# A change to a kernel

A Trainium2 kernel in raw Bass. Each change is traced through the code before it is run; then its result is given, and at the end why.

## The inputs

From the reference program:

~~~python
D_MODEL = 1024
BATCH = 1
SEQ = 512
DEPTH = 2
CHUNK = 64
Q_BLOCK = 128
N_MIXERS = 2
ATTN_HEADS = 8
ATTN_HEAD_DIM = 64
ATTN_WIDTH = ATTN_HEADS * 2 * ATTN_HEAD_DIM
ROPE_DIM = ATTN_HEAD_DIM // 4
ROPE_THETA = 500000.0
CONV_WIDTH = 3
CONV_CH = D_MODEL
D_FF = -(-8 * D_MODEL // (3 * 256)) * 256
ALPHA = (2 * DEPTH) ** 0.25
BETA = (8 * DEPTH) ** -0.25
N_ATTN_LAYERS = (DEPTH + 1) // 2
N_CONV_LAYERS = DEPTH // 2
LN_EPS = 1e-5
NEG_INF = -1e30
DEPTH_2 = 1
N_HEADS_ATTN = 8
N_KV_HEADS = 2
HEAD_DIM_ATTN = 64
ATTN_GROUP = N_HEADS_ATTN // N_KV_HEADS
WINDOW = 128
ATTN_BLOCK = WINDOW
N_REL_BUCKETS = 32
REL_MAX_DISTANCE = 128
N_HEADS_MLSTM = 4
HEAD_DIM_MLSTM = 128
MLSTM_CHUNK = 64
CONV_WIDTH_2 = 5
ATTN_Q_W = N_HEADS_ATTN * HEAD_DIM_ATTN
ATTN_KV_W = N_KV_HEADS * HEAD_DIM_ATTN
MLSTM_W = N_HEADS_MLSTM * HEAD_DIM_MLSTM
MLSTM_GATE_W = 2 * 2 * N_HEADS_MLSTM
MERGE_W = 2 * D_MODEL
D_IN_PROJ = sum(IN_SPLITS)
N_GROUPS = 4
EXPERTS_PER_GROUP = 8
TOP_K_EXPERT = 2
def setup_inputs(seed=0):
    out = dict(first_inputs(seed))
    for name, value in second_inputs(seed + 1).items():
        if name != "x":
            out[name + "_2"] = value
    return out
def setup_inputs(seed=0):
    import zlib
    import numpy as np
    out = dict(_drawn_inputs(seed))
    spreads = {}
    factors = {'attn_lambda_q2': 5.712,
     'attn_subln_g': 2.909,
     'norm1_g_2': 3.376,
     'attn_q_gain_2': 6.664,
     'attn_k_gain_2': 7.375,
     'attn_sink_2': 8.0,
     'mlstm_conv_b_2': 18.733,
     'mlstm_out_gain_2': 4.933,
     'merge_b_2': 7.072,
     'norm2_g_2': 2.704,
     'b_router_group_2': 3.343,
     'b_router_expert_2': 3.149}
    for name, (base, spread) in spreads.items():
        noise = np.random.default_rng([zlib.crc32(name.encode()), seed]).standard_normal(out[name].shape)
        drawn = base * np.exp(spread * noise) if base else spread * noise
        out[name] = __import__('jax').numpy.asarray(drawn.astype(out[name].dtype))
    for name, factor in factors.items():
        out[name] = (out[name] * factor).astype(out[name].dtype)
    return out
~~~

## The kernel

This version passes the check below. Parts that the changes do not touch are left out, as marked.

~~~python
import math
from contextlib import ExitStack, contextmanager
import numpy as np
import concourse.bass as bass
from concourse import mybir
F32 = mybir.dt.float32
F32R = mybir.dt.float32r
I32 = mybir.dt.int32
U32 = mybir.dt.uint32
ALU = mybir.AluOpType
ACT = mybir.ActivationFunctionType
AX_X = mybir.AxisListType.X
P = 128
SEQ = 512
TILES = SEQ // P
D = 1024
DC = D // P
BANKF = 512
HEADS = 8
# ... lines 20 to 27 left out
RMS_EPS = 1e-6
LAM_INIT = 0.8 - 0.6 * math.exp(0.0)
NEG = -1e30
# ... lines 31 to 35 left out
MH = 4
TAPS = 5
PADT = TAPS // 2
QW, KVW, MW = 512, 128, 512
# ... lines 40 to 55 left out
HUGE = 3e38
RING = 4
# ... lines 58 to 72 left out
class Count:
    def __init__(self, sem):
        self.sem, self.start, self.n, self.first = sem, 0, 0, 0
    def add(self, k=1):
        self.n += k
        return self.now
    @property
    def now(self):
        return self.start + self.n
    def mod(self, m):
        return (self.first + self.n) % m
@contextmanager
def turns(eng, n, per):
    if isinstance(n, int) and n < 1:
        return
    first = {c: c.now for c in per}
    with eng.Fori(0, n) as i:
        for c, k in per.items():
            c.start, c.n, c.first = i * k + first[c], 0, first[c]
        yield i
        for c, k in per.items():
            assert c.n == k, (c.sem, c.n, k)
    for c, k in per.items():
        c.start, c.n, c.first = first[c] + n * k, 0, first[c] + n * k
# ... lines 97 to 103 left out
def build(nc, A, out):
    ctx = ExitStack()
    with ctx:
        base = (nc.sbuf_base + 63) // 64 * 64
        at = [base]
        def place(name, shape, dt, where=at):
            size = int(np.prod(shape[1:])) * 4
            t = nc.alloc_sbuf_tensor_at(name, shape, dt, offset=where[0])
            where[0] += (size + 31) // 32 * 32
            return t
        def sem(name):
            return ctx.enter_context(nc.semaphore(name))
        wraw = place("wraw", [P, RING, 2, BANKF], F32)
        whi = place("whi", [P, RING, 2, BANKF], F32R)
# ... lines 118 to 123 stand in the diff
        gb = place("gb", [P, 2, D], F32)
        ident = place("ident", [P, P], F32)
        stats = place("stats", [P, TILES, 2, 6], F32)
        mv = place("mv", [P, TILES, 2], F32)
        rstd = place("rstd", [P, TILES], F32)
        epsc = place("epsc", [P, 2], F32)
# ... lines 130 to 132 left out
        arena = at[0]
        aa = [arena]
# ... lines 135 to 151 left out
        assert at_free + 8192 <= nc.sbuf_usable_end
        af = [arena]
# ... lines 154 to 157 left out
        wo_at = (at_scr, at_free, arena, arena + 8192)
        wo_hi = [place(f"wo_hi{i}", [P, 2, BANKF], F32R, [wo_at[i]])[:, :, :] for i in range(RING)]
        wo_lo = [place(f"wo_lo{i}", [P, 2, BANKF], F32R, [wo_at[i] + 4096])[:, :, :] for i in range(RING)]
        ac = [arena]
# ... lines 162 to 167 left out
        ad = [arena]
        q2T = place("q2T", [P, HEADS // 2, SEQ], F32, ad)
        k2T = place("k2T", [P, KVH, SEQ], F32, ad)
        v2 = place("v2", [P, TILES, KVW], F32, ad)
        qkm = place("qkm", [P, 2 * MH, SEQ], F32, ad)
        vm = place("vm", [P, TILES * MH, P + 1], F32, ad)
        som = place("som", [P, TILES, MW], F32, ad)
        tail = ad[0]
        mgs = place("mgs", [P, 2 * DC, SEQ], F32, ad)
        ad[0] += 128
        negM = place("negM", [P, SEQ], F32, ad)
        acol = place("acol", [P, TILES, 68], F32, ad)
# ... lines 180 to 189 stand in the diff
        sq2 = place("sq2", [P, TILES, BANKF], F32, ag)
        ag = [tail]
        gwraw = place("gwraw", [P, DC, 16], F32, [tail + 16384])
        gwhi = place("gwhi", [P, DC, 4, 32], F32R, [tail + 16384 + 512])
        gwlo = place("gwlo", [P, DC, 4, 32], F32R, [tail + 16384 + 512 + 4096])
# ... lines 195 to 197 left out
        cpad = [place(f"cpad{m}", [P, MH, SEQ + 2 * PADT], F32, [tail + 16384 + m * 8256]) for m in range(2)]
        assert tail + 16384 + 2 * 8256 <= tail + 32768 + 128
        au = [arena]
        uhi = place("uhi", [P, DC, SEQ], F32R, au)
        ulo = place("ulo", [P, DC, SEQ], F32R, au)
        assert au[0] <= tail
# ... lines 204 to 207 left out
        ae = [arena]
# ... lines 209 to 213 left out
        assert ar[0] <= nc.sbuf_usable_end
        ae = [base]
# ... lines 216 to 220 left out
        assert ae[0] <= base + RING * 2 * BANKF * 4
        ae = [base + RING * 2 * BANKF * 4]
# ... lines 223 to 247 left out
        before = gb[:, 1, 384:512]
# ... lines 249 to 257 left out
        ps = ctx.enter_context(nc.psum_tensor("ps", [P, 8, BANKF], F32))
# ... lines 259 to 331 left out
        ya_hi = sem("ya_hi")
        ya_lo = sem("ya_lo")
# ... lines 334 to 336 left out
        st_full = sem("st_full")
        mrow_full = sem("mrow_full")
        wt_part = sem("wt_part")
        wt_ready = sem("wt_ready")
# ... lines 341 to 351 stand in the diff
        u_hi = sem("u_hi")
        u_lo = sem("u_lo")
        x2_stored = [sem(f"x2_stored{n}") for n in range(2)]
        route_in = sem("route_in")
# ... lines 356 to 378 left out
        out_done = sem("out_done")
        scr4 = scr[:, :, :].rearrange("p a (b n) -> p (a b) n", n=BANKF)
        def sc2(k, w):
            return scr[:, 0, (k % 2) * 512:(k % 2) * 512 + w]
# ... lines 383 to 388 stand in the diff
        wo = A["attn_w_o"][0].rearrange("(k p) n -> p k n", p=P)
        block = ctx.enter_context(nc.Block())
        @block.sync
        def _(sp):
# ... lines 393 to 400 left out
            def load(parts):
                j = pair[0]
                slot_free(j)
                for dst, src in parts(j % RING):
                    sp.dma_start(dst, src).then_inc(w_loaded[j % RING], 16)
# ... lines 406 to 439 left out
            def looped(n, parts):
                j0 = pair[0]
                with sp.Fori(0, n) as g:
                    for u in range(RING):
# ... lines 444 to 446 left out
                        for dst, src in parts(g, u, s):
                            sp.dma_start(dst, src).then_inc(w_loaded[s], 16)
# ... lines 449 to 488 left out
        def _(act):
            loads = [Count(w_loaded[s]) for s in range(RING)]
            hi, step = Count(w_hi), Count(act_step)
# ... lines 492 to 494 left out
            def split(cols=BANKF, dmas=1, behind=RING, dst=None):
                s = hi.mod(RING)
                act.wait_ge(w_loaded[s], loads[s].add(16 * dmas))
                if dst is None and hi.first + hi.n >= RING:
                    act.wait_ge(w_used, hi.now - (behind - 1))
                act.copy(whi[:, s, :, 0:cols] if dst is None else dst, wraw[:, s, :, 0:cols]).then_inc(w_hi, 1)
                hi.add()
# ... lines 502 to 507 left out
            def roots(t, kinds):
                for kind in kinds:
                    act.wait_ge(ms_ready, sd.now + 1)
                    act.activation(rstd[:, t:t + 1], mv[:, t, 1:2], ACT.Sqrt, bias=epsc[:, kind:kind + 1],
                                   scale=1.0 if kind == 0 else 1.0 / D).then_inc(sd_ready, 1)
# ... lines 513 to 524 left out
            act.dma_start(ident[:, :], A["c_ident"]).then_inc(const_in, 16)
# ... lines 526 to 545 left out
            act.activation(lams[:, 2:4], lams[:, 0:2], ACT.Exp).then_inc(lam_exp, 1)
# ... lines 547 to 551 left out
            for k in range(U1 + 4):
                if k < U1:
# ... lines 554 to 558 left out
                    for c in range(2):
                        act.activation(prob[:, u % 2, c, 0:nk], ps[:, 2 * (u % 2) + c, 0:nk], ACT.Exp,
                                       bias=nmax[:, u % 2, c:c + 1],
                                       accum_out=lsum[:, u % 2, c:c + 1]).then_inc(exp_done, 1)
                if 1 <= k <= U1:
# ... lines 564 to 568 left out
                    act.copy(attnT[:, u % 2, 0:nk], ps[:, 4 + u % 2, 0:nk]).then_inc(at_ready, 1)
                if k >= 4:
# ... lines 571 to 575 left out
                    act.activation(osq[:, :], otok[:, b, h * P:(h + 1) * P], ACT.Square,
                                   accum_out=oss[:, u:u + 1]).then_inc(o_sq, 1)
# ... lines 578 to 580 left out
            act.activation(orstd[:, :], oss[:, :], ACT.Sqrt).then_inc(osd_ready, 1)
            for b in range(TILES):
                act.wait_ge(on_turned, b + 1)
                act.activation(xhi[:, :, b * P:(b + 1) * P].rearrange("p (b c) n -> p b c n", b=2),
                               ps[:, 2 * b:2 * b + 2, :].rearrange("p b (c n) -> p b c n", c=4),
                               ACT.Identity, scale=gsub[:, 1:2]).then_inc(oh_ready, 1)
            used.add(24 + 8)
            free, kh = Count(acc_free), Count(k_hi)
# ... lines 589 to 594 left out
            def product_groups(n, dmas, cols, take, keep, next_split):
                per = {c: RING for c in (hi, used)} | {c: 1 for c in (free, kh, side)}
                per |= {c: 16 * dmas for c in loads}
                def body(g, following):
# ... lines 599 to 601 left out
                    act.wait_ge(acc_free, free.now)
# ... lines 603 to 605 left out
                    act.wait_ge(acc_free, free.add())
# ... lines 607 to 610 left out
            def ffn(next_split, kinds=(0,)):
# ... lines 612 to 616 left out
                first = hi.now - RING
                for _ in range(FC - 3 * RING):
                    split()
                for i in range(RING):
                    act.wait_ge(w_used, first + 2 * (i + 1))
# ... lines 622 to 646 left out
            act.dma_start(vecs[:, :], A["l_vecs"]).then_inc(vec_in, 16)
            act.dma_start(cut[:, :, :], A["c_cut"]).then_inc(vec_in, 16)
            n2s = Count(n2_sd)
            def root2(cols):
                act.wait_ge(n2_ms, n2s.now + 1)
                act.activation(ds2[:, 0:cols], ds2[:, 0:cols], ACT.Sqrt).then_inc(n2_sd, 1)
# ... lines 653 to 661 left out
            for d in range(2):
                f = slice(64 * d + 32, 64 * d + 36)
                act.wait_ge(gate_arg, d + 1)
                act.activation(rows[f, 1, :], rows[f, 1, :], ACT.Exp).then_inc(gate_exp, 1)
            for d in range(2):
                f = slice(64 * d + 32, 64 * d + 36)
                act.wait_ge(gate_exp, d + 1)
                act.activation(rows[f, 2, :], rows[f, 1, :], ACT.Ln, bias=1.0).then_inc(gate_ln, 1)
            act.wait_ge(vec_in, 32)
            used.add(4 * 3)
            first = used.now
            left = [4 * len(PARTS) - (RING - 1)]
            def side_kept(g):
                act.wait_ge(w_used, first + 4 * (g + 1))
                for b in range(4):
                    if g == OM:
                        ins = act.activation(som[:, b, :], ps[:, 4 + b, :], ACT.Sigmoid)
                    else:
                        n = 4 * (g - MG) + b
                        ins = act.activation(mgs[:, n, :], ps[:, 4 + b, :], ACT.Sigmoid, bias=vecs[:, V_MERGE + n:V_MERGE + n + 1])
                    ins.then_inc(bank_free, 1)
            def keep_probs(j):
                n, h = divmod(j, HEADS)
# ... lines 685 to 688 left out
                act.copy(pT2(j, w), ps[:, 2, 0:w]).then_inc(c2_keptT, 1)
            for k in range(U1 + 2):
# ... lines 691 to 694 left out
                if k < U1:
                    n, h = divmod(k, HEADS)
# ... lines 697 to 700 left out
                    act.activation(sc2(k, w), sc2(k, w), ACT.Exp, bias=nmax[:, 0, k % 2:k % 2 + 1],
                                   accum_out=lsum[:, 0, k % 2:k % 2 + 1]).then_inc(c2_exp, 1)
                    act.activation(lsum[:, 1, k % 2:k % 2 + 1], vecs[:, V_SINK + h:V_SINK + h + 1], ACT.Exp,
                                   bias=nmax[:, 0, k % 2:k % 2 + 1]).then_inc(c2_exp, 1)
                    for _ in range(1 if k == 0 else sum(c for _, _, c in STEPS[k - 1])):
                        if left[0]:
                            left[0] -= 1
                            split()
                if 10 <= k < 14:
                    for n in range(2 * (k - 10), 2 * (k - 10) + 2):
                        act.wait_ge(conv_done, n + 1)
                        act.activation(qkm[:, n, :], qkm[:, n, :], ACT.Silu, bias=vecs[:, V_CONVB + n:V_CONVB + n + 1]).then_inc(conv_silu, 1)
                if k >= 2 and k % HEADS == 1:
                    n = (k - 2) // HEADS
                    act.wait_ge(c2_out, k - 1)
                    act.copy(q2T[:, :, n * P:(n + 1) * P], ps[:, 3, :].rearrange("p (c n) -> p c n", n=P)).then_inc(ya_kept, 1)
# ... lines 717 to 742 stand in the diff
                act.wait_ge(u_sum, half + 1)
                act.copy(uhi[:, 4 * half:4 * half + 4, :], mgs[:, 4 * half:4 * half + 4, :]).then_inc(u_hi, 1)
            for _ in range(RING):
                split()
            act.dma_start(rwraw[:, :, :], A["l_router"].rearrange("(k p) n -> p k n", p=P)).then_inc(route_in, 16)
            act.dma_start(gb[:, 1, 256:648], A["c_route"]).then_inc(route_in, 16)
            act.dma_start(rbias, A["l_router_b"].partition_broadcast(P)).then_inc(route_in, 16)
            def split_and_store(t):
                xt_split(t)
                act.wait_ge(xn_ready, 32 + 2 * (t + 1))
                act.dma_start(x2d[t * P:(t + 1) * P, :], scr[:, t % 2, :]).then_inc(x2_stored[t % 2], 16)
            norm_tail(lambda: None, (1,), split_tile=split_and_store)
            act.wait_ge(e_arg, 1)
            act.activation(earg[:, :, :], earg[:, :, :], ACT.Exp).then_inc(e_exp, 1)
            act.wait_ge(routed, 1)
            more = act.value_load(be[0:1, UNITS:UNITS + 1], min_val=EXPERTS // 2 - 1, max_val=PAIRS - 1)
            def keep_tokens(n):
                act.wait_ge(xg_turned, n + 1)
                act.copy(mx[:, :, :].rearrange("p (b c) n -> p b (c n)", b=2), ps[:, 4:6, :]).then_inc(mx_ready, 1)
# ... lines 762 to 773 left out
        def _(pool):
            lo = Count(w_lo)
            def split(cols=BANKF, dst=None):
                s = lo.mod(RING)
                pool.wait_ge(w_hi, lo.now + 1)
                h, l = dst or (whi[:, s, :, 0:cols], wlo[:, s, :, 0:cols])
                pool.tensor_tensor(l, wraw[:, s, :, 0:cols], h.bitcast(F32), ALU.subtract).then_inc(w_lo, 1)
                lo.add()
            def extra_splits(his, los):
                for dst in zip(his, los):
                    split(dst=dst)
            def splits(n, cols=BANKF):
                with turns(pool, n // RING, {lo: RING}):
                    for _ in range(RING):
                        split(cols)
                for _ in range(n % RING):
                    split(cols)
            splits(6 * 4 + 4)
            extra_splits(wo_hi, wo_lo)
            splits(FC // 2 * 4 + FC - 2 * RING)
            extra_splits(down_hi, down_lo)
            splits(RING)
            splits(DC * 4, 3 * P)
            extra_splits(cout_hi, cout_lo)
            splits(RING)
            splits(FC // 2 * 4 + FC - 2 * RING)
            extra_splits(down_hi, down_lo)
            splits(RING)
            splits(4)
# ... lines 803 to 807 left out
            g4 = gwraw[:, :, :].rearrange("p k (q h) -> p k q h", h=4)
            pool.tensor_copy(gwhi[:, :, :, 0:4], g4).then_inc(pool_step, 1)
            pool.wait_ge(pool_step, 3)
            pool.tensor_tensor(gwlo[:, :, :, 0:4], g4, gwhi[:, :, :, 0:4].bitcast(F32), ALU.subtract).then_inc(gw_split, 1)
            splits(4, 2 * KVW)
# ... lines 813 to 822 stand in the diff
            pool.tensor_copy(rwhi[:, :, :], rwraw[:, :, :]).then_inc(pool_step, 1)
            pool.wait_ge(pool_step, 4)
            pool.tensor_tensor(rwlo[:, :, :], rwraw[:, :, :], rwhi[:, :, :].bitcast(F32), ALU.subtract).then_inc(rw_split, 1)
            pool.wait_ge(w_lo, lo.now)
# ... lines 827 to 838 left out
            def column(m, n):
# ... lines 840 to 843 left out
                pool.tensor_tensor(mark[:, :], ident[:, 0:1], ident[:, 0:1], ALU.mult).then_inc(idx_now, 1)
                steps.add()
            def gather(n):
# ... lines 847 to 849 left out
                pool.indirect_dma_start(xg[:, :], None, x2d[:, :], bass.IndirectOffsetOnAxis(ap=nowi[:, 0, 0:1], axis=0),
                                        bounds_check=last_token, oob_is_err=False).then_inc(xg_in, 16)
            def scatter(n):
                pool.wait_ge(y_kept, n + 2)
                column(1, n)
                pool.indirect_dma_start(y2d[:, :], bass.IndirectOffsetOnAxis(ap=nowi[:, 1, 0:1], axis=0), ybuf[:, :], None,
# ... lines 856 to 864 left out
        def _(dve):
            step = Count(dve_step)
            used, free, tfull = Count(w_used), Count(acc_free), Count(tile_full)
            ms, xn, xtlo = Count(ms_ready), Count(xn_ready), Count(xt_lo)
            gbs = Count(gb_in)
            def run(ins, count=step):
                ins.then_inc(count.sem, 1)
                dve.wait_ge(count.sem, count.add())
# ... lines 873 to 1078 left out
            s3 = sq2[:, :, :].rearrange("p t (h e) -> p (t h) e", e=DH2)
# ... lines 1080 to 1121 left out
            def conv(n):
# ... lines 1123 to 1126 left out
                for k in range(1, TAPS):
                    run(dve.scalar_tensor_tensor(y, cpad[m][:, c, k:k + SEQ], tap(k), y, ALU.mult, ALU.add), cv if k == TAPS - 1 else step)
            dve.wait_ge(w_used, used.add(4))
            for b in range(MH):
                run(dve.tensor_copy(cpad[0][:, b, PADT:PADT + SEQ], ps[:, b, :]), qmk)
            first = used.now
            mx2, pr2 = Count(c2_max), Count(c2_prob)
            dve.wait_ge(relb_in, 16 * HEADS)
            for k in range(U1):
                n, h = divmod(k, HEADS)
# ... lines 1137 to 1139 left out
                q = slice(k % 2, k % 2 + 1)
                if ENDED.get(k) == KM:
                    dve.wait_ge(w_used, first + 4)
                    for b in range(MH):
                        run(dve.tensor_copy(cpad[1][:, b, PADT:PADT + SEQ], ps[:, 4 + b, :]), bf)
                if ENDED.get(k) == VM:
                    dve.wait_ge(w_used, first + 8)
                    for b in range(TILES):
                        run(dve.tensor_copy(vm[:, MH * b:MH * (b + 1), 0:P], ps[:, 4 + b, :].rearrange("p (h e) -> p h e", e=P)), bf)
                    dve.wait_ge(cols_full, 1)
                    run(dve.tensor_copy(acol[:, :, :], ps[:, 4, 0:4 * 68].rearrange("p (t c) -> p t c", c=68)), ck)
# ... lines 1151 to 1154 left out
                run(dve.tensor_tensor_reduce(sc2(k, w), ps[:, k % 2, 0:w], relb[:, h, j0:j0 + w], 1.0,
                                             vecs[:, V_SINK + h:V_SINK + h + 1], ALU.add, ALU.max, ds2[:, 32 + k % 2:33 + k % 2]))
                run(dve.tensor_scalar(nmax[:, 0, q], ds2[:, 32 + k % 2:33 + k % 2], -1.0, None, ALU.mult), mx2)
                if k < 2:
                    gate_scan(k)
                elif k < 10:
                    conv(k - 2)
                dve.wait_ge(c2_exp, 2 * k + 2)
                run(dve.tensor_tensor(rsum[:, 0, q], lsum[:, 0, q], lsum[:, 1, q], ALU.add))
# ... lines 1164 to 1219 stand in the diff
                for g in (ga_, gm_):
                    par = free.mod(2)
                    dve.wait_ge(w_used, used.add(2))
                    run(dve.tensor_tensor(g, g, ps[:, 4 * par:4 * par + 4, :], ALU.mult), free)
                run(dve.tensor_tensor(ga_, ga_, gm_, ALU.add), us)
                dve.wait_ge(u_hi, half + 1)
                run(dve.tensor_tensor(ulo[:, 4 * half:4 * half + 4, :], ga_, uhi[:, 4 * half:4 * half + 4, :].bitcast(F32), ALU.subtract), ul)
            def add_half(t, a):
                c = slice(a * BANKF, (a + 1) * BANKF)
                h, x = hres[:, t, c], scr[:, t % 2, c]
# ... lines 1230 to 1245 left out
            tok4 = lambda v, n: v.unsqueeze(1).to_broadcast([P, TILES, n])
            run(dve.tensor_tensor(el[:, :, :], lg[:, :, 0:EXPERTS], tok4(rbias[:, 0:EXPERTS], EXPERTS), ALU.add))
            run(dve.tensor_tensor(gl[:, :, :], lg[:, :, EXPERTS:ROUTE], tok4(rbias[:, EXPERTS:ROUTE], GROUPS2), ALU.add))
            col = lambda v, n: v.unsqueeze(2).to_broadcast([P, TILES, n])
            R = lambda n: rs[:, n, 0, :]
            M1 = 1024.0
            def first_max(v, n, top, at, tmp, mask):
                run(dve.tensor_reduce(top, v, AX_X, ALU.max))
                run(dve.tensor_tensor(tmp, v, col(top, n), ALU.is_lt))
                run(dve.scalar_tensor_tensor(tmp, tmp, M1, tok4(iota[:, 0:n], n), ALU.mult, ALU.add))
                run(dve.tensor_reduce(at, tmp, AX_X, ALU.min))
                run(dve.tensor_tensor(mask, tok4(iota[:, 0:n], n), col(at, n), ALU.is_equal))
# ... lines 1258 to 1352 left out
            for t in range(TILES):
                dve.wait_ge(y_in[t], 32)
                for k in range(TOP):
                    run(dve.scalar_tensor_tensor(hres[:, t, :], wexp[2 * t + k][:, 0:D],
                                                 wk[:, k, t:t + 1], hres[:, t, :], ALU.mult, ALU.add), xn if k else step)
        @block.tensor
        def _(pe):
            pair = Count(w_used)
            xt = Count(xt_full)
            free, klo, xlow, xnr = Count(acc_free), Count(k_lo), Count(xt_lo), Count(xn_ready)
            def pair_ready(ahead=0):
                pe.wait_ge(w_lo, pair.now + 1 + ahead)
            def three(dst, ahi, alo, bhi, blo, start, stop):
                pe.matmul(dst, ahi, bhi, start=start, stop=False)
                pe.matmul(dst, ahi, blo, start=False, stop=False)
                return pe.matmul(dst, alo, bhi, start=False, stop=stop)
            def turn(t, src):
                for c in range(DC):
                    mm = pe.transpose(ps[:, 2 * t + c // 4, (c % 4) * P:(c % 4 + 1) * P], src[:, c * P:(c + 1) * P], ident[:, :])
# ... lines 1372 to 1374 left out
            def turn_normed(t, source=None):
                src = source(t) if source else hres[:, t, :]
                for b in range(2):
                    pe.wait_ge(xn_ready, xnr.add())
                    for c in range(4 * b, 4 * b + 4):
                        mm = pe.transpose(ps[:, 2 * t + b, (c % 4) * P:(c % 4 + 1) * P], src[:, c * P:(c + 1) * P], ident[:, :])
                    mm.then_inc(xt_full, 1)
                    xt.add()
            def token_group(cols=BANKF, chunks=DC):
                par = free.mod(2)
                for u in range(chunks // 2):
# ... lines 1386 to 1388 left out
                    s = pair.mod(RING)
                    for c in range(2):
                        k = 2 * u + c
                        for t in range(TILES):
                            tok = slice(t * P, (t + 1) * P)
                            mm = three(ps[:, 4 * par + t, 0:cols], xhi[:, k, tok], xlo[:, k, tok],
# ... lines 1395 to 1401 stand in the diff
                for u in range(chunks // 2):
                    pair_ready()
                    if u == 2:
                        pe.wait_ge(xt_lo, xlow.now)
                    s = pair.mod(RING)
                    for c in range(2):
                        k = 2 * u + c
                        for b in range(banks):
                            f = slice(b * P, (b + 1) * P)
                            mm = three(ps[:, 4 * par + b, :], whi[:, s, c, f], wlo[:, s, c, f],
# ... lines 1412 to 1417 stand in the diff
                base = klo.now
                row_sums(hhi, hlo, FC, list(zip(down_hi, down_lo)), source, middle=middle,
                         ready=lambda k, t: pe.wait_ge(k_lo, base + k // 2 + 1))
                klo.add(FC // 2)
            def row_sums(ahi, alo, chunks, extra, source=None, ready=None, halves=(1, 0), order=(0, 1, 2, 3), middle=RING):
                tail = RING + len(extra)
                def products(t, half, k0, bhi, blo):
                    for c in range(2):
                        tok = slice(t * P, (t + 1) * P)
                        mm = three(ps[:, 2 * t + half, :], ahi[:, k0 + c, tok], alo[:, k0 + c, tok],
                                   bhi[:, c, :], blo[:, c, :], k0 + c == 0, k0 + c == chunks - 1)
                    return mm
                ring = lambda n: (whi[:, (pair.mod(RING) + n) % RING, :, :], wlo[:, (pair.mod(RING) + n) % RING, :, :])
                pe.wait_ge(acc_free, free.now - 1)
                late = (free.first + free.n - 1) % 2
                if chunks > tail:
                    for tiles in ((2 - 2 * late, 3 - 2 * late), (2 * late, 2 * late + 1)):
                        for n in range(2):
                            pair_ready(n)
                            if tiles[0] == 2 * late:
                                pe.wait_ge(acc_free, free.now)
# ... lines 1439 to 1444 left out
                    for k0 in range(2, chunks - tail, 2):
# ... lines 1446 to 1452 left out
                ks = range(chunks - tail, chunks, 2)
# ... lines 1454 to 1456 left out
                for p, t in enumerate(order):
                    pe.wait_ge(acc_free, free.now - (1 if chunks <= tail and t // 2 != late else 0))
# ... lines 1459 to 1541 left out
            pe.wait_ge(acc_free, free.now)
            row_sums(xhi, xlo, DC, list(zip(wo_hi, wo_lo)), halves=(0, 1), ready=lambda k, t: pe.wait_ge(ol_ready, t + 1))
            ffn()
            groups(pe, DC, {pair: RING, free: 1}, lambda g: feature_group(3))
            base = klo.now
            row_sums(yhi, ylo, DC, list(zip(cout_hi, cout_lo)), order=CONV_ORDER,
                     ready=lambda k, t: pe.wait_ge(k_lo, base + k + 2))
# ... lines 1549 to 1551 left out
            def token_cols(cols):
                if free.first + free.n >= 2:
                    pe.wait_ge(acc_free, free.now - 1)
# ... lines 1555 to 1576 left out
            pe.wait_ge(acc_free, free.now - 1)
# ... lines 1578 to 1580 left out
            pe.wait_ge(acc_free, free.now)
# ... lines 1582 to 1603 left out
            for k in range(U1 + 2):
                if k < U1:
# ... lines 1606 to 1612 left out
                    pe.matmul(ps[:, k % 2, 0:(hi_ - lo_) * P], q2T[half, h // 2, n * P:(n + 1) * P],
                              k2T[half, h // GROUP, lo_ * P:hi_ * P], start=True, stop=True).then_inc(c2_full, 1)
                if 1 <= k <= U1:
                    j = k - 1
                    n, h = divmod(j, HEADS)
# ... lines 1618 to 1621 left out
                    else:
                        pe.wait_ge(qm_kept, MH)
                    for m in range(hi_ - lo_):
                        mm = pe.transpose(ps[:, 2, m * P:(m + 1) * P], sc2(j, (m + 1) * P)[:, m * P:(m + 1) * P], ident[:, :])
                    mm.then_inc(c2_turned, 1)
                if k >= 2:
                    j = k - 2
                    n, h = divmod(j, HEADS)
# ... lines 1630 to 1638 left out
                if ENDED.get(k) == VM:
                    pe.wait_ge(gate_rows, 2)
                    for n, src in enumerate((arow, nmrow)):
                        pe.wait_ge(bank_free, 4 * VM + n + 1)
                        for t in range(TILES):
                            mm = pe.transpose(ps[:, 4 + n, t * 68:(t + 1) * 68], src[0:68, t * P:(t + 1) * P], ident[0:68, 0:68])
                    mm.then_inc(cols_full, 1)
                if k < U1:
                    for g, u, c in STEPS[k]:
                        part(g, u, c, 4, token=g in (VM, OM))
            pe.wait_ge(ya_kept, TILES)
# ... lines 1650 to 1692 stand in the diff
            pe.wait_ge(rw_split, 1)
            for t in range(TILES):
                tok = slice(t * P, (t + 1) * P)
                for k in range(DC):
                    mm = three(ps[:, 0, t * ROUTE:(t + 1) * ROUTE], xhi[:, k, tok], xlo[:, k, tok],
# ... lines 1698 to 1714 left out
            rows_of = (slice(0, HALFB), slice(HALFB, P))
            def expert_pass(bank, stat, k, chunks, s, at, inc=False):
                for half in range(2):
                    mm = pe.matmul(ps[rows_of[half], bank, :], stat[:, k, rows_of[half]],
                                   wexp[s + half][:, at:at + BANKF], start=(k == 0), stop=(k == chunks - 1))
                    if inc:
                        mm.then_inc(m_used, 1)
            def hidden(n):
# ... lines 1723 to 1725 left out
                for quad in range(2):
                    for bank in range(2):
                        s = 4 * quad + 2 * bank
# ... lines 1729 to 1765 left out
V_OG = 19
V_MERGE = 23
V_CONV = 39
def buckets():
    rel = np.arange(NREL) - (2 * P - 1)
    half, exact = BUCKETS // 2, BUCKETS // 4
    n = np.abs(rel)
    nf = np.maximum(n, 1).astype(np.float32)
    large = exact + (np.log(nf / np.float32(exact)) / np.float32(math.log(128 / exact))
                     * np.float32(half - exact)).astype(np.int32)
    large = np.minimum(large, half - 1)
    b = np.where(rel > 0, half, 0) + np.where(n < exact, n, large)
    m = np.zeros((BUCKETS + 1, NREL), np.float32)
    inside = n <= P
    m[b[inside], np.nonzero(inside)[0]] = 1.0
    m[BUCKETS, ~inside] = 1.0
# ... lines 1782 to 1788 stand in the diff
    a[:, 0:P] = i
    a[:, P:2 * P] = i[:, None] < i
    a[:, 2 * P:3 * P] = 1.0
    a[:, 3 * P:3 * P + TOP * TILES] = i[:, None] + P * np.arange(TOP * TILES) + 1
    return a
def constants():
    pos = np.arange(SEQ, dtype=np.float32)
    inv = np.float32(500000.0) ** (-np.arange(0, ROPE, 2, dtype=np.float32) / np.float32(ROPE))
    ang = (pos[:, None] * inv[None, :]).astype(np.float32)
    lay = lambda a: np.ascontiguousarray(
        np.repeat(a.astype(np.float32).reshape(TILES, P, 1, HALF), 8, axis=2).transpose(1, 0, 2, 3))
    return {
        "c_ident": np.eye(P, dtype=np.float32),
        "c_cos": lay(np.cos(ang)),
        "c_sin": lay(np.sin(ang)),
        "c_buckets": buckets(),
        "c_cut": cut(),
        "c_route": route_constants(),
    }
def layout(v):
    v = {k: np.ascontiguousarray(a) for k, a in v.items()}
    v["l_conv_w"] = np.ascontiguousarray(v["conv_w"][0].reshape(3, DC, P).transpose(2, 0, 1))
    col = lambda a: a.reshape(-1, P).T
    vec = np.zeros((P, 96), np.float32)
    vec[:, V_QG] = np.tile(v["attn_q_gain_2"][0], 2)
    vec[:, V_KG] = np.tile(v["attn_k_gain_2"][0], 2)
    for d in range(2):
        for kind in range(2):
            vec[64 * d + 32 * kind:64 * d + 32 * kind + MH, V_GATE] = v["mlstm_gate_b_2"][0, d, kind]
    vec[:, V_SINK:V_SINK + HEADS] = v["attn_sink_2"][0]
    vec[:, V_CONVB:V_CONVB + 8] = col(v["mlstm_conv_b_2"][0])
    vec[:, V_OG:V_OG + MH] = v["mlstm_out_gain_2"][0].T
# ... lines 1821 to 1823 left out
    v["l_router"] = np.concatenate([v["w_router_expert_2"][0], v["w_router_group_2"][0]], axis=1)
    v["l_router_b"] = np.concatenate([v["b_router_expert_2"][0], v["b_router_group_2"][0]])
    v["l_rel_table"] = np.concatenate([v["rel_bias_table_2"], np.full((1, HEADS), NEG, np.float32)])
# ... lines 1827 to 1843 left out
~~~

## The check

Each version is built for the chip and then run in the instruction-level simulator with its race detector on. The run must end, and the outputs must be finite and agree with the reference within bounds. A version can fail by a data race, a semaphore race, a deadlock, NaN or inf, wrong values, a read of memory that it has not written, or a refusal by the build. The simulator fills memory that was never written with NaN and refuses most reads of bytes that still belong to an earlier tile.

## Change 1, to the kernel above

~~~diff
--- before.py
+++ after.py
@@ -118,6 +118,8 @@
         wlo = place("wlo", [P, RING, 2, BANKF], F32R)
         xhi = place("xhi", [P, DC, SEQ], F32R)
         xlo = place("xlo", [P, DC, SEQ], F32R)
+        wt = place("wt", [P, TILES, SEQ], F32, [at[0] - 24576])
+        sw1 = place("sw1", [P, TILES, SEQ], F32, [at[0] - 8192])
         hres = place("hres", [P, TILES, D], F32)
         at_scr = at[0]
         scr = place("scr", [P, 2, D], F32)
@@ -180,10 +182,12 @@
         enm = place("enm", [P, TILES, 68], F32, ad)
         ds2 = place("ds2", [P, 64], F32, ad)
         vecs = place("vecs", [P, 96], F32, ad)
+        nums = place("nums", [P, 2, TILES, P + 1], F32, [arena + 8192])
+        assert arena + 8192 + 2 * TILES * (P + 1) * 4 <= arena + 14336
         at2 = [ad[0]]
         relb = place("relb", [P, HEADS, 3 * P], F32, at2)
         am = [ad[0]]
-        wt = place("wt", [P, 2, SEQ], F32, am)
+        osum = place("osum", [P, P], F32, am)
         hacc = place("hacc", [P, TILES, MH, P], F32, am)
         ag = [tail]
         qn = place("qn", [P, TILES, BANKF], F32, ag)
@@ -341,11 +345,11 @@
         sw_ready = sem("sw_ready")
         num_full = sem("num_full")
         num_kept = sem("num_kept")
-        hm_ms = sem("hm_ms")
+        h_kept = sem("h_kept")
+        hm_sq = sem("hm_sq")
         hm_sd = sem("hm_sd")
         hm_done = sem("hm_done")
         hm_turned = sem("hm_turned")
-        hm_gain = sem("hm_gain")
         ym_hi = sem("ym_hi")
         ym_lo = sem("ym_lo")
         u_sum = sem("u_sum")
@@ -383,6 +387,7 @@
         def pT2(k, w):
             return scr[:, 1, (k % 2) * 512:(k % 2) * 512 + w]
         cut = gb[:, 1, 0:2 * P].rearrange("p (d t) -> p d t", d=2)
+        sw = [scr4, sw1[:, :, :]]
         relkept = qkT[:, HEADS:2 * HEADS, :]
         otok = qk[:, :, :, :].rearrange("p a t n -> p (a t n)").rearrange("p (b d) -> p b d", d=D)
         wq = A["attn_w_qkv"][0].rearrange("(k p) n -> p k n", p=P)
@@ -717,26 +722,42 @@
             used.add(4 * len(PARTS))
             act.wait_ge(cols_kept, 2)
             act.activation(enm[:, :, :], enm[:, :, :], ACT.Exp).then_inc(enm_ready, 1)
-            for u in range(2 * MH):
+            def weigh(u):
                 h, d = divmod(u, 2)
-                if u == 4:
-                    for _ in range(RING):
-                        split()
                 act.wait_ge(mrow_full, u + 1)
                 for si in range(TILES):
                     n = u * TILES + si
-                    t0, t1 = ((si + 1) * P, SEQ) if d == 0 else (0, si * P)
-                    if n >= 2:
-                        act.wait_ge(sw_ready, n - 1)
-                    a = acol[:, si, 64 * d + h:64 * d + h + 1]
-                    dia = slice(si * P, (si + 1) * P)
-                    if t1 > t0:
-                        act.activation(wt[:, n % 2, t0:t1], ps[:, 4, t0:t1], ACT.Exp, bias=a).then_inc(wt_part, 1)
-                    act.activation(wt[:, n % 2, dia], ps[:, 5, dia], ACT.Exp, bias=a).then_inc(wt_ready, 1)
-            act.wait_ge(hm_ms, 1)
-            act.activation(ds2[:, 0:16], ds2[:, 0:16], ACT.Sqrt).then_inc(hm_sd, 1)
-            act.wait_ge(hm_gain, 1)
-            act.copy(xhi[:, 4:8, :], scr4).then_inc(ym_hi, 1)
+                    t0, t1 = (si * P, SEQ) if d == 0 else (0, (si + 1) * P)
+                    if n >= 4:
+                        act.wait_ge(sw_ready, n - 3)
+                    act.activation(wt[:, si, t0:t1], ps[:, 4 + u % 2, t0:t1], ACT.Exp,
+                                   bias=acol[:, si, 64 * d + h:64 * d + h + 1]).then_inc(wt_part, 1)
+            def keep_num(u):
+                act.wait_ge(num_full, u + 1)
+                if u >= 2:
+                    act.wait_ge(h_kept, u - 1)
+                for b in range(2):
+                    ins = act.copy(nums[:, u % 2, 2 * b:2 * b + 2, :], ps[:, 6 + b, 0:258].rearrange("p (t c) -> p t c", c=P + 1))
+                ins.then_inc(num_kept, 1)
+            def squares(h):
+                act.wait_ge(h_kept, 2 * h + 2)
+                for t in range(TILES):
+                    ins = act.activation(osum[:, :], hacc[:, t, h, :], ACT.Square, accum_out=ds2[:, 16 + 4 * h + t:17 + 4 * h + t])
+                ins.then_inc(hm_sq, 1)
+            for u in range(2 * MH + 1):
+                if u < 2 * MH:
+                    weigh(u)
+                if u >= 1:
+                    keep_num(u - 1)
+                if u >= 3 and u % 2:
+                    squares((u - 3) // 2)
+                if 3 <= u < 7:
+                    split()
+            squares(MH - 1)
+            act.activation(ds2[:, 16:32], ds2[:, 16:32], ACT.Sqrt, bias=epsc[:, 1:2], scale=1.0 / P).then_inc(hm_sd, 1)
+            for h in range(MH):
+                act.wait_ge(hm_turned, h + 1)
+                act.activation(xhi[:, 4 + h, :], ps[:, 4 + h, :], ACT.Identity, scale=vecs[:, V_OG + h:V_OG + h + 1]).then_inc(ym_hi, 1)
             for half in range(2):
                 for _ in range(RING):
                     split()
@@ -813,10 +834,18 @@
             splits(4 * 8)
             pool.wait_ge(w_used, lo.now)
             pool.wait_ge(ya_kept, TILES)
-            pool.tensor_copy(xhi[:, 0:4, :], q2T[:, :, :]).then_inc(ya_hi, 1)
-            pool.wait_ge(ya_hi, 1)
-            pool.tensor_tensor(xlo[:, 0:4, :], q2T[:, :, :], xhi[:, 0:4, :].bitcast(F32), ALU.subtract).then_inc(ya_lo, 1)
-            splits(4)
+            for u in range(2 * MH):
+                d = u % 2
+                for si in range(TILES):
+                    dia = slice(si * P, (si + 1) * P)
+                    pool.wait_ge(wt_part, u * TILES + si + 1)
+                    pool.affine_select(out=wt[:, si, dia], in_=wt[:, si, dia], pattern=[[1 - 2 * d, P]], compare_op=ALU.is_ge, fill=0.0, base=0, channel_multiplier=2 * d - 1).then_inc(wt_ready, 1)
+                if u < 4:
+                    pool.tensor_copy(xhi[:, u, :], q2T[:, u, :]).then_inc(ya_hi, 1)
+                    pool.wait_ge(ya_hi, u + 1)
+                    pool.tensor_tensor(xlo[:, u, :], q2T[:, u, :], xhi[:, u, :].bitcast(F32), ALU.subtract).then_inc(ya_lo, 1)
+                else:
+                    split()
             splits(4)
             splits(8)
             pool.wait_ge(route_in, 48)
@@ -1164,56 +1193,55 @@
                 run(dve.reciprocal(rsum[:, 1, q], rsum[:, 0, q]))
                 run(dve.tensor_scalar(sc2(k, w), sc2(k, w), rsum[:, 1, q], None, ALU.mult), pr2)
             used.add(4 * len(PARTS))
-            swc, nk_ = Count(sw_ready), Count(num_kept)
-            swc, nk_ = Count(sw_ready), Count(num_kept)
-            parts = 0
-            for u in range(2 * MH):
+            swc, hk, hd, yml = Count(sw_ready), Count(h_kept), Count(hm_done), Count(ym_lo)
+            def weigh(u):
                 h, d = divmod(u, 2)
-                if d == 0:
-                    dve.wait_ge(st_full, h + 1)
                 for si in range(TILES):
-                    n = u * TILES + si
                     t0, t1 = (si * P, SEQ) if d == 0 else (0, (si + 1) * P)
-                    dve.wait_ge(wt_ready, n + 1)
-                    if (si < TILES - 1) if d == 0 else (si > 0):
-                        parts += 1
-                        dve.wait_ge(wt_part, parts)
-                    if u >= 1 and si == 0:
-                        dve.wait_ge(num_full, u)
-                    run(dve.scalar_tensor_tensor(scr4[:, si, t0:t1], ps[:, si, t0:t1], float(P) ** -0.5, wt[:, n % 2, t0:t1],
+                    if d == 0:
+                        dve.wait_ge(st_full, h * TILES + si + 1)
+                    if u >= 2 and si == 0:
+                        dve.wait_ge(num_full, u - 1)
+                    dve.wait_ge(wt_ready, u * TILES + si + 1)
+                    run(dve.scalar_tensor_tensor(sw[d][:, si, t0:t1], ps[:, si, t0:t1], float(P) ** -0.5, wt[:, si, t0:t1],
                                                  ALU.mult, ALU.mult), swc)
-                dve.wait_ge(num_full, u + 1)
+            def keep_num(u):
+                h, d = divmod(u, 2)
+                dve.wait_ge(num_kept, u + 1)
                 if u == 0:
                     dve.wait_ge(enm_ready, 1)
-                num = [ps[:, 6 + t // 2, (t % 2) * 129:(t % 2) * 129 + 129] for t in range(TILES)]
-                for b in range(2):
-                    run(dve.tensor_copy(ds2[:, 2 * b:2 * b + 2], ps[:, 6 + b, 0:258].rearrange("p (t c) -> p t c", c=129)[:, :, P]))
-                run(dve.scalar_tensor_tensor(ds2[:, 4:8], ds2[:, 0:4], -1.0, ds2[:, 0:4], ALU.mult, ALU.max))
+                den = nums[:, u % 2, :, P]
+                run(dve.scalar_tensor_tensor(ds2[:, 4:8], den, -1.0, den, ALU.mult, ALU.max))
                 run(dve.tensor_tensor(ds2[:, 4:8], ds2[:, 4:8], enm[:, :, 64 * d + h], ALU.max))
                 run(dve.reciprocal(ds2[:, 8:12], ds2[:, 4:8]))
-                for t in range(TILES):
-                    dst = hacc[:, t, h, :]
-                    cnt = nk_ if t == TILES - 1 else step
-                    if d == 0:
-                        run(dve.tensor_scalar(dst, num[t][:, 0:P], ds2[:, 8 + t:9 + t], None, ALU.mult), cnt)
-                    else:
-                        run(dve.scalar_tensor_tensor(dst, num[t][:, 0:P], ds2[:, 8 + t:9 + t], dst, ALU.mult, ALU.add), cnt)
-            hv = hacc[:, :, :, :].rearrange("p t h e -> p (t h) e")
-            s3 = scr[:, :, :].rearrange("p a (b e) -> p (a b) e", e=P)
-            run(dve.tensor_tensor(s3, hv, hv, ALU.mult))
-            run(dve.tensor_reduce(ds2[:, 0:16], s3, AX_X, ALU.add))
-            run(dve.tensor_scalar(ds2[:, 0:16], ds2[:, 0:16], 1.0 / P, RMS_EPS, ALU.mult, ALU.add), Count(hm_ms))
+                num, hv = nums[:, u % 2, :, 0:P], hacc[:, :, h, :]
+                r = ds2[:, 8:12].unsqueeze(2).to_broadcast([P, TILES, P])
+                if d == 0:
+                    run(dve.tensor_tensor(hv, num, r, ALU.mult), hk)
+                else:
+                    run(dve.tensor_tensor(num, num, r, ALU.mult))
+                    run(dve.tensor_tensor(hv, hv, num, ALU.add), hk)
+            def open_gate(h):
+                dve.wait_ge(hm_sq, h + 1)
+                run(dve.tensor_tensor(hacc[:, :, h, :], hacc[:, :, h, :], som[:, :, h * P:(h + 1) * P], ALU.mult))
+            for u in range(2 * MH + 1):
+                if u < 2 * MH:
+                    weigh(u)
+                if u >= 1:
+                    keep_num(u - 1)
+                if u >= 4 and u % 2 == 0:
+                    open_gate((u - 4) // 2)
+            open_gate(MH - 1)
             dve.wait_ge(hm_sd, 1)
-            run(dve.reciprocal(ds2[:, 0:16], ds2[:, 0:16]))
-            run(dve.tensor_tensor(hv, hv, ds2[:, 0:16].unsqueeze(2).to_broadcast([P, 16, P]), ALU.mult))
-            run(dve.tensor_tensor(hv, hv, som[:, :, :].rearrange("p t (h e) -> p (t h) e", e=P), ALU.mult), Count(hm_done))
-            dve.wait_ge(hm_turned, 1)
-            hg = Count(hm_gain)
+            run(dve.reciprocal(ds2[:, 16:32], ds2[:, 16:32]))
             for h in range(MH):
-                run(dve.tensor_scalar(scr4[:, h, :], ps[:, h, :], vecs[:, V_OG + h:V_OG + h + 1], None, ALU.mult),
-                    hg if h == MH - 1 else step)
-            dve.wait_ge(ym_hi, 1)
-            run(dve.tensor_tensor(xlo[:, 4:8, :], scr4, xhi[:, 4:8, :].bitcast(F32), ALU.subtract), Count(ym_lo))
+                hv = hacc[:, :, h, :]
+                run(dve.tensor_tensor(hv, hv, ds2[:, 16 + 4 * h:20 + 4 * h].unsqueeze(2).to_broadcast([P, TILES, P]), ALU.mult), hd)
+            for h in range(MH):
+                dve.wait_ge(ym_hi, h + 1)
+                run(dve.scalar_tensor_tensor(xlo[:, 4 + h, :], ps[:, 4 + h, :], vecs[:, V_OG + h:V_OG + h + 1],
+                                             xhi[:, 4 + h, :].bitcast(F32), ALU.mult, ALU.subtract), yml)
+            us, ul = Count(u_sum), Count(u_lo)
             us, ul = Count(u_sum), Count(u_lo)
             for half in range(2):
                 ga_, gm_ = mgs[:, 4 * half:4 * half + 4, :], mgs[:, 8 + 4 * half:12 + 4 * half, :]
@@ -1395,7 +1423,7 @@
                                        whi[:, s, c, 0:cols], wlo[:, s, c, 0:cols], k == 0, k == chunks - 1)
                     mm.then_inc(w_used, 1)
                     pair.add()
-            def feature_group(banks, chunks=DC, first=0):
+            def feature_group(banks, chunks=DC, first=0, between=None):
                 par = free.mod(2)
                 if free.first + free.n >= 2:
                     pe.wait_ge(acc_free, free.now - 1)
@@ -1412,6 +1440,8 @@
                                        xhi[:, first + k, :], xlo[:, first + k, :], k == 0, k == chunks - 1)
                     mm.then_inc(w_used, 1)
                     pair.add()
+                    if between and u == 0:
+                        between()
                 free.add()
             def ffn(source=None, middle=RING):
                 groups(pe, FC // 2, {pair: RING, free: 1}, lambda g: feature_group(4))
@@ -1650,43 +1680,53 @@
             pe.wait_ge(bank_free, 4 * len(PARTS))
             pe.wait_ge(conv_silu, 2 * MH)
             pe.wait_ge(conv_silu, 2 * MH)
-            for u in range(2 * MH):
+            def strengths(h):
+                for si in range(TILES):
+                    if h:
+                        pe.wait_ge(sw_ready, (2 * h - 1) * TILES + si + 1)
+                    pe.matmul(ps[:, si, :], qkm[:, MH + h, si * P:(si + 1) * P], qkm[:, h, :], start=True, stop=True).then_inc(st_full, 1)
+            def row(u):
                 h, d = divmod(u, 2)
-                if d == 0:
-                    if u:
-                        pe.wait_ge(sw_ready, u * TILES)
-                    for si in range(TILES):
-                        mm = pe.matmul(ps[:, si, :], qkm[:, MH + h, si * P:(si + 1) * P], qkm[:, h, :], start=True, stop=True)
-                    mm.then_inc(st_full, 1)
-                if u >= 1:
-                    pe.wait_ge(wt_ready, u * TILES)
-                    pe.wait_ge(wt_part, u * (TILES - 1))
+                if u >= 2:
+                    pe.wait_ge(wt_part, (u - 1) * TILES)
                 r = 64 * d + h
-                for bank in (4, 5):
-                    mm = pe.matmul(ps[:, bank, :], ident[0:68, r:r + 1].to_broadcast([68, P]), negM[0:68, :],
-                                   start=True, stop=(bank == 4))
-                for t in range(TILES):
-                    mm = pe.matmul(ps[:, 5, t * P:(t + 1) * P], ident[:, :], cut[:, d, :], start=False, stop=(t == TILES - 1))
-                mm.then_inc(mrow_full, 1)
+                pe.matmul(ps[:, 4 + u % 2, :], ident[0:68, r:r + 1].to_broadcast([68, P]), negM[0:68, :],
+                          start=True, stop=True).then_inc(mrow_full, 1)
+            def numerators(u):
+                h, d = divmod(u, 2)
                 pe.wait_ge(sw_ready, (u + 1) * TILES)
                 if u:
                     pe.wait_ge(num_kept, u)
                 for t in range(TILES):
                     ss = range(t + 1) if d == 0 else range(t, TILES)
                     for si in ss:
-                        mm = pe.matmul(ps[:, 6 + t // 2, (t % 2) * 129:(t % 2) * 129 + 129], scr4[:, si, t * P:(t + 1) * P],
+                        mm = pe.matmul(ps[:, 6 + t // 2, (t % 2) * 129:(t % 2) * 129 + 129], sw[d][:, si, t * P:(t + 1) * P],
                                        vm[:, si * MH + h, :], start=(si == ss[0]), stop=(si == ss[-1]))
                 mm.then_inc(num_full, 1)
-            pe.wait_ge(hm_done, 1)
-            for h in range(MH):
-                for t in range(TILES):
-                    mm = pe.transpose(ps[:, h, t * P:(t + 1) * P], hacc[:, t, h, :], ident[:, :])
-            mm.then_inc(hm_turned, 1)
-            pe.wait_ge(ya_lo, 1)
-            pe.wait_ge(ym_lo, 1)
+            row(0)
+            strengths(0)
+            for u in range(2 * MH):
+                h, d = divmod(u, 2)
+                if u + 1 < 2 * MH:
+                    row(u + 1)
+                if d and h + 1 < MH:
+                    strengths(h + 1)
+                numerators(u)
+            def turn_heads():
+                pe.wait_ge(num_kept, 2 * MH)
+                for h in range(MH):
+                    pe.wait_ge(hm_done, h + 1)
+                    for t in range(TILES):
+                        mm = pe.transpose(ps[:, 4 + h, t * P:(t + 1) * P], hacc[:, t, h, :], ident[:, :])
+                    mm.then_inc(hm_turned, 1)
+            pe.wait_ge(ya_lo, MH)
+            pe.wait_ge(sw_ready, 2 * MH * TILES)
+            assert free.mod(2) == 0
             for half in range(2):
-                for branch in range(2):
-                    feature_group(4, 4, 4 * branch)
+                feature_group(4, 4, 0, between=None if half else turn_heads)
+                if not half:
+                    pe.wait_ge(ym_lo, MH)
+                feature_group(4, 4, 4)
             row_sums(uhi, ulo, DC, [], normed, halves=(0, 1), middle=2,
                      ready=lambda k, t: pe.wait_ge(u_lo, k // 4 + 1))
             pe.wait_ge(xt_lo, xlow.now)
@@ -1782,7 +1822,7 @@
     return m
 def cut():
     s, t = np.arange(P)[:, None], np.arange(P)[None, :]
-    return np.ascontiguousarray(np.stack([np.where(t < s, NEG, 0.0), np.where(t > s, NEG, 0.0)], axis=1).astype(np.float32))
+    return np.ascontiguousarray(np.stack([np.where(t < s, 0.0, HUGE), np.where(t > s, 0.0, HUGE)], axis=1).astype(np.float32))
 def route_constants():
     i = np.arange(P)
     a = np.zeros((P, 392), np.float32)
~~~

### Trace

1. Hunks in order.
- `wt` becomes [P, 4, 512] at `at[0] - 24576`, and `sw1` is new at `at[0] - 8192`.
- `nums` is placed at `arena + 8192`, and `osum` takes the start of `am`.
- Semaphores `h_kept` and `hm_sq` are added, `hm_ms` and `hm_gain` removed. `sw` pairs `scr4` with `sw1`.
- ACT: `weigh`, `keep_num`, `squares`, one Sqrt on `ds2[:, 16:32]`, four Identity writes of `xhi[:, 4 + h]`.
- Pool: `affine_select` on diagonals of `wt`, with the ya split and four weight splits interleaved.
- DVE: pipelined `weigh`, `keep_num`, `open_gate`, and the final scaling.
- PE: `between` in `feature_group`, `strengths`, `row`, `numerators`, `turn_heads`. `cut()` gets new constants.

2. Space. `xlo` is 8*512*4 = 16384 bytes and ends at `at[0]`, with `xhi` just before it. `wt` covers [-24576, -16384), exactly `xhi[:, 4:8]`. `sw1` covers [-8192, 0), exactly `xlo[:, 4:8]`. Does a projection still read them? The first `wt` write waits `mrow_full`, which comes from a PE matmul issued after every projection matmul, and the skill page on TensorE says matmuls complete in program order. `nums` has 2*4*129*4 = 4128 bytes, ending at arena+12320. It lies over `k2T` (arena+8192 to 12288) and the first 32 bytes of `v2`, whose attention reads by PE precede `num_full`. The assert holds. `osum` plus `hacc` is 512 + 8192 bytes, less than `relb`'s 12288 at the same base.

3. PE `row(u)` and ACT `weigh(u)`. `row(0)` and `row(1)` use banks 4 and 5 with no wait beyond the earlier `bank_free`. `row(2)` reuses bank 4 and waits `wt_part` 4, the four reads of u=0. `row(7)` reuses bank 5 and waits 24, which covers u=5. For n=4 (u=1, si=0) ACT waits `sw_ready` 1, the DVE read of slot 0. For n=31 it waits 28, the read by u=6, si=3. The slots are protected.

4. Masking. At d=0 the pattern is [[1, P]] with multiplier -1, so t - s >= 0 is kept. At d=1 it keeps s - t >= 0. Both match the removed NEG masks. Pool waits `wt_part` n+1 and DVE waits `wt_ready` n+1, so ACT's off-diagonal columns are ordered too. `wt` is in SBUF, so the operand is legal for Pool. Without the additive mask, could Exp overflow above the diagonal? It may, depending on the gate data, but the fill replaces those elements before DVE multiplies. The new `cut()` values have no printed reader left apart from the DMA into `cut`.

5. Numerators and strengths. DVE `weigh(0)` writes `scr4` and `weigh(1)` writes `sw1`. `weigh(2)` waits `num_full` 1 before rewriting `scr4`, and `weigh(7)` waits 6, after the `sw1` reads of u=5. `strengths(1)` waits `sw_ready` 5, 6, 7, 8 for banks 0 to 3, all of u=1. `numerators(1)` waits `num_kept` 1 before rewriting banks 6 and 7. ACT copies `nums` slot 0 for u=2 after `h_kept` 1, and slot 1 for u=7 after 6. The counts hold.

6. Is there a cycle? ACT iteration u runs `weigh(u)` and then `keep_num(u-1)`. PE issues `row(u+1)` before `numerators(u)`. At odd u, `strengths(h+1)` needs only DVE `weigh(u)`, which needs `wt_ready` and `num_full` u-1, both upstream. `squares(0)` at ACT u=3 needs `h_kept` 2, from DVE iteration 2. ACT splits at u=3..6 feed Pool splits at u=4..7. Totals afterwards: ACT 4+8+4, Pool 4+4+8, equal. No cycle appears.

7. Output end. The `between` call at u=0 turns heads into banks 4..7 while the first group accumulates in 0..3, after `sw_ready` 32 freed those banks. `num_kept` 8 follows ACT's last reads of banks 4..7. ACT writes `xhi[:, 4 + h]` after `hm_turned`, which follows DVE's reads of `wt`. DVE reads bank 4+h after `ym_hi` h+1, so it does not overlap ACT there. The next group writes banks 4..7 after `ym_lo` 4.

8. `ds2` at the end. `squares(h)` issues four Square activations, each with `accum_out=ds2[:, 16 + 4 * h + t:...]`, and only the last carries `.then_inc(hm_sq, 1)`. For h=3 they write columns 28, 29, 30, 31. DVE waits on `hm_sq` in `open_gate`, h+1 each time, so `hacc` is not multiplied by `som` too early. Who orders ACT's own later read?

9. The printed sequence is `squares(MH - 1)` followed at once by `act.activation(ds2[:, 16:32], ds2[:, 16:32], ACT.Sqrt, bias=epsc[:, 1:2], scale=1.0 / P)`. The last wait ACT executes before it is `h_kept` 8, inside `squares(3)` and ahead of the Squares. No `act.wait_ge(hm_sq, ...)` stands between the write of column 31 and its read. The removed version had the sums made by DVE, and its ACT waited `hm_ms` 1; that wait left with the move of the sum to ACT.

10. Does ACT's FIFO order close this? The skill page "VectorE: DVE Perf Modes" says a ScalarE accumulator output used as the next instruction's scale is read stale without a semaphore. Here the accumulator is the next instruction's tensor input; FIFO issue is not completion of the write. The kernel itself guards the same shape: ACT does Exp into `rows[f, 1, :]`, then executes `act.wait_ge(gate_exp, d + 1)` before its own Ln reads it. Pool and DVE likewise wait on their own counters through `pool_step` and `run`. The read of columns 28..31 is therefore unordered with their write, and column 31 is the closest. Older columns (h=0..2) have no ACT wait on `hm_sq` either, but `h_kept` 8 follows `open_gate(1)`, so heads 0 and 1 are covered.

11. Addition to step 10 on that coverage: DVE runs `open_gate(2)` in iteration 8 after `keep_num(7)`, but `keep_num(7)` waits `num_kept` 8, which ACT raises after `squares(2)`, so `h_kept` 8 covers head 2 too. Head 2 is likewise ordered by semaphores. The finding rests on head 3.

12. Remaining places. DVE reads `ds2[:, 16:32]` after `hm_sd`, and each of its own steps goes through `run`. The repeated `osum` writes are never read. `epsc[:, 1:2]` with scale 1/P parallels `roots` kind 1 with 1/D; its fill is in left-out lines.

13. Weighing. Slots, banks, counts and masks close. The one open place is ACT's Sqrt reading accumulators that ACT's immediately preceding Squares write, with no wait on `hm_sq`. It is present on every schedule, so the race detector is expected to report it before any value comparison. Wrong values or an inf from unmasked Exp rank well behind. The forecast is a data race.

Verdict before the run: it fails with a data race (chance of passing: 10 in 100).

### Result

The version produced NaN or inf.

~~~text
NonfiniteError: dt.float32@ps_set+2304:[[4096, 128], [1, 256]]_acted has 19 nonfinite elements, 0.0579833984375%
~~~

## Trying a fix

Element 2304 of `ps` is bank 4, column 256; 256 columns of 128 partitions have 19 bad values, 0.058 percent. That is ACT's Exp in `weigh(u)`, u even, si=2. With t < s on the diagonal, `negM` plus the `acol` bias is positive and unbounded, so Exp overflows. The change removed the NEG matmuls; Pool's later fill, which step 4 relied on, cannot prevent the inf. The argument needs an upper bound before every Exp, in both directions. DVE can apply it into `wt` while both row banks and Pool's mask stay; restoring the NEG matmuls would take a second bank per row. Steps 9 and 10's missing wait is separate: Sqrt needs `hm_sq` 4 for `ds2[:, 16:32]`, and is mended too.

~~~diff
--- before.py
+++ after.py
@@ -348,4 +348,5 @@
         h_kept = sem("h_kept")
         hm_sq = sem("hm_sq")
+        wt_arg = sem("wt_arg")
         hm_sd = sem("hm_sd")
         hm_done = sem("hm_done")
@@ -725,12 +726,8 @@
             def weigh(u):
                 h, d = divmod(u, 2)
-                act.wait_ge(mrow_full, u + 1)
                 for si in range(TILES):
-                    n = u * TILES + si
                     t0, t1 = (si * P, SEQ) if d == 0 else (0, (si + 1) * P)
-                    if n >= 4:
-                        act.wait_ge(sw_ready, n - 3)
-                    act.activation(wt[:, si, t0:t1], ps[:, 4 + u % 2, t0:t1], ACT.Exp,
-                                   bias=acol[:, si, 64 * d + h:64 * d + h + 1]).then_inc(wt_part, 1)
+                    act.wait_ge(wt_arg, u * TILES + si + 1)
+                    act.activation(wt[:, si, t0:t1], wt[:, si, t0:t1], ACT.Exp).then_inc(wt_part, 1)
             def keep_num(u):
                 act.wait_ge(num_full, u + 1)
@@ -755,4 +752,5 @@
                     split()
             squares(MH - 1)
+            act.wait_ge(hm_sq, MH)
             act.activation(ds2[:, 16:32], ds2[:, 16:32], ACT.Sqrt, bias=epsc[:, 1:2], scale=1.0 / P).then_inc(hm_sd, 1)
             for h in range(MH):
@@ -1195,6 +1193,12 @@
             used.add(4 * len(PARTS))
             swc, hk, hd, yml = Count(sw_ready), Count(h_kept), Count(hm_done), Count(ym_lo)
+            wa = Count(wt_arg)
             def weigh(u):
                 h, d = divmod(u, 2)
+                dve.wait_ge(mrow_full, u + 1)
+                for si in range(TILES):
+                    t0, t1 = (si * P, SEQ) if d == 0 else (0, (si + 1) * P)
+                    run(dve.tensor_scalar(wt[:, si, t0:t1], ps[:, 4 + u % 2, t0:t1],
+                                          acol[:, si, 64 * d + h:64 * d + h + 1], 80.0, ALU.add, ALU.min), wa)
                 for si in range(TILES):
                     t0, t1 = (si * P, SEQ) if d == 0 else (0, (si + 1) * P)
~~~

Exp of at most 80 is finite, and the fill then zeroes the masked half. Kept arguments should lie at or below zero, likely, since `negM` is built in left-out lines. DVE rewrites a `wt` slot only after its own read; `wt_part` follows `wt_arg`, so PE's row wait covers the new PSUM read. No cycle appears: row u needs only `weigh(u - 2)`. Risks are one more semaphore and hidden races around `nums` or `osum`, where only the last ACT instruction signals. Chance of passing: 77 in 100.

The patched version failed with a data race.

~~~text
RaceCondition: Single-core race (core 0)
WRITE(osum_119) without proper synchronization with prior op WRITE(osum_119) which is Activation instruction #684, but this WRITE is only synchronized with Activation instructions through #677.
Prior Instruction I-2481 : ACT Activation wait:S[h_kept]>=2 out=[dt.float32@osum_119_set:[[128, 128], [1, 128]], dt.float32@ds2_115_set+16:[[64, 128], [1, 1]]] in=[dt.float32@hacc_120_set:[[2048, 128], [1, 128]], 0, 1, 0] func=ActivationFunctionType.Square 
Current Instruction I-2482 : ACT Activation out=[dt.float32@osum_119_set:[[128, 128], [1, 128]], dt.float32@ds2_115_set+17:[[64, 128], [1, 1]]] in=[dt.float32@hacc_120_set+512:[[2048, 128], [1, 128]], 0, 1, 0] func=ActivationFunctionType.Square 
~~~

### A second try, on top of the first

The first fault is gone: no overflow is reported, and the run reaches a race that the change also brought and the inf had hidden. Instructions #684 and its successor (I-2481, I-2482) are head 0's Squares for t=0 and t=1: accumulator columns 16 and 17, `hacc` offsets 0 and 512. Both write all of `osum`. Only t=3 increments `hm_sq`, and ACT waits on nothing between them, so its waits cover instructions only through #677. The same slip lies between later tokens and from one head to the next. Each Square must signal, and the following one must wait for that count. DVE then needs four counts a head, and the Sqrt all 16. Separate scratch per Square would need more space than `osum` has.

~~~diff
--- before.py
+++ after.py
@@ -740,6 +740,7 @@
                 act.wait_ge(h_kept, 2 * h + 2)
                 for t in range(TILES):
-                    ins = act.activation(osum[:, :], hacc[:, t, h, :], ACT.Square, accum_out=ds2[:, 16 + 4 * h + t:17 + 4 * h + t])
-                ins.then_inc(hm_sq, 1)
+                    if h or t:
+                        act.wait_ge(hm_sq, TILES * h + t)
+                    act.activation(osum[:, :], hacc[:, t, h, :], ACT.Square, accum_out=ds2[:, 16 + 4 * h + t:17 + 4 * h + t]).then_inc(hm_sq, 1)
             for u in range(2 * MH + 1):
                 if u < 2 * MH:
@@ -752,5 +753,5 @@
                     split()
             squares(MH - 1)
-            act.wait_ge(hm_sq, MH)
+            act.wait_ge(hm_sq, MH * TILES)
             act.activation(ds2[:, 16:32], ds2[:, 16:32], ACT.Sqrt, bias=epsc[:, 1:2], scale=1.0 / P).then_inc(hm_sd, 1)
             for h in range(MH):
@@ -1227,5 +1228,5 @@
                     run(dve.tensor_tensor(hv, hv, num, ALU.add), hk)
             def open_gate(h):
-                dve.wait_ge(hm_sq, h + 1)
+                dve.wait_ge(hm_sq, TILES * (h + 1))
                 run(dve.tensor_tensor(hacc[:, :, h, :], hacc[:, :, h, :], som[:, :, h * P:(h + 1) * P], ALU.mult))
             for u in range(2 * MH + 1):
~~~

Every write of `osum` now waits for the one before, including across heads, and no wait needs a later instruction, so no cycle arises. DVE's gate waits for 4, 8, 12 and 16, the Sqrt for 16, matching the 16 increments. The copies in `keep_num` write disjoint halves, and the later one's signal should cover the earlier. What remains is a fault further on, in the head turning or merge, that neither run has reached. Chance of passing: 80 in 100.

The patched version passed the check.

The check passes, so the inf and the race are gone; nothing was run on a chip. Bounding the exponent cures the overflow; it leaves the kept weights unchanged only if their exponents are at most 80, which rests on left-out lines. Nothing reads `osum`, so the second patch's waits between Squares likely change no value and only order writes that the detector reports. Exp now waits for DVE each time. "From one head to the next" is false: `wt_arg` already ordered heads 0 to 1 and 1 to 2, and `h_kept` 8, which DVE raises after waiting `num_kept` 8, ordered heads 2 to 3. The Sqrt's wait was not tested alone.

## Why change 1 failed

The check counts a nonfinite Exp result where it is produced, so a later fill by Pool's `affine_select` comes too late; that rule comes from the first message. Before the change, PE added `cut` with NEG into bank 5, so the diagonal's exponents were bounded before ACT read them.

The second fault has its own rule, from the second message: two ACT writes of the same bytes need a wait that orders them, though both are on one engine and nothing reads them. Before the change DVE made the squares in one instruction, so no two squares wrote the same bytes.

On a chip the fill should discard the infinities before DVE reads `wt` (not run), so only the checker likely objects to the overflow.

The trace in hindsight. Step 4 met the first fault and closed it: "It may, depending on the gate data, but the fill replaces those elements before DVE multiplies." It assumed that only values reaching DVE count, though the check lists NaN or inf apart from wrong values. Step 13 then ranked the inf well behind, and its "The one open place" was false: the overflow and the `osum` writes were open too.

The data race it forecast was real in kind, but at another place. Step 12 passed over it with "The repeated `osum` writes are never read": a write after a write needs no reader to be reported. Step 8 had already noted that only the last Square signals. No run tested the read in steps 9 to 11 alone: the overflow and then the `osum` race stopped the runs before it, and the patched version waits for all the Squares before the Sqrt. Step 10 was right that `h_kept` 8 covers heads 0 and 1, and step 11 adds head 2. The byte counts of step 2 recount correctly.

To carry over. When a mask moves from before an Exp to after it, bound the unmasked exponent. If it has no upper bound, count the Exp output itself as a possible inf, even where a later fill overwrites it. Check a scratch tile that is never read for unordered writes too.
